# A change to a kernel

A Trainium2 kernel in raw Bass. Each change is traced through the code before it is run; then its result is given, and at the end why.

## The inputs

From the reference program:

~~~python
D_MODEL = 1024
BATCH = 1
SEQ = 1024
DEPTH = 2
CHUNK = 64
Q_BLOCK = 128
RMS_EPS = 1e-6
N_BUCKETS = 32
MAX_DISTANCE = 128
A_HEADS = 4
A_HEAD_DIM = 64
A_V_DIM = 2 * A_HEAD_DIM
A_WIDTH = A_HEADS * A_V_DIM
B_HEADS = 8
B_HEAD_DIM = 64
B_WIDTH = B_HEADS * B_HEAD_DIM
IDX_HEADS = 8
IDX_DIM = 64
TOPK_MAX = 256
BIAS_HEADS = A_HEADS + B_HEADS
L0_WIDTH = A_WIDTH + B_WIDTH
L0_SIZES = (A_HEADS * 2 * A_HEAD_DIM, A_HEADS * 2 * A_HEAD_DIM, A_WIDTH,
            B_WIDTH, B_HEAD_DIM, B_HEAD_DIM,
            IDX_HEADS * IDX_DIM, IDX_DIM, IDX_HEADS,
            L0_WIDTH)
L0_COLS = sum(L0_SIZES)
C_HEADS = 16
C_NOPE = 64
C_ROPE = 32
C_V = 64
Q_LORA = 384
KV_LORA = 256
C_WIDTH = C_HEADS * C_V
ROPE_THETA = 10000.0
L1_SIZES = (Q_LORA, KV_LORA, C_ROPE, C_WIDTH)
L1_COLS = sum(L1_SIZES)
N_EVEN = (DEPTH + 1) // 2
N_ODD = DEPTH // 2
DEPTH_2 = 1
HEAD_DIM = 64
MIX_WIDTH = D_MODEL
ATTN_WIDTH = MIX_WIDTH // 2
FOURIER_WIDTH = MIX_WIDTH - ATTN_WIDTH
Q_PER_KV = 4
def setup_inputs(seed=0):
    out = dict(first_inputs(seed))
    for name, value in second_inputs(seed + 1).items():
        if name != "x":
            out[name + "_2"] = value
    return out
def setup_inputs(seed=0):
    import zlib
    import numpy as np
    out = dict(_drawn_inputs(seed))
    spreads = {}
    factors = {'e_norm': 3.543,
     'e_lam_k1': 5.14,
     'e_lam_q2': 5.408,
     'e_subln': 7.591,
     'o_norm': 8.0,
     'o_q_norm': 8.0,
     'o_kv_norm': 8.0,
     'final_norm': 2.769,
     'rel_bias_2': 4.604,
     'b_ada_2': 3.554,
     'norm_mix_g_2': 8.0,
     'norm_ffn_g_2': 8.0,
     'b_fourier_2': 8.0,
     'q_norm_g_2': 8.0,
     'k_norm_g_2': 8.0,
     'sink_2': 8.0}
    for name, (base, spread) in spreads.items():
        noise = np.random.default_rng([zlib.crc32(name.encode()), seed]).standard_normal(out[name].shape)
        drawn = base * np.exp(spread * noise) if base else spread * noise
        out[name] = __import__('jax').numpy.asarray(drawn.astype(out[name].dtype))
    for name, factor in factors.items():
        out[name] = (out[name] * factor).astype(out[name].dtype)
    return out
~~~

## The kernel

This version passes the check below. Parts that the changes do not touch are left out, as marked.

~~~python
import math
from contextlib import ExitStack
import numpy as np
import concourse.bass as bass
from concourse import mybir
F32 = mybir.dt.float32
F32R = mybir.dt.float32r
I32 = mybir.dt.int32
U32 = mybir.dt.uint32
BF16 = mybir.dt.bfloat16
ALU = mybir.AluOpType
ACT = mybir.ActivationFunctionType
# ... lines 13 to 15 left out
D = 1024
NB = SEQ // P
# ... lines 18 to 32 left out
class Core:
    def __init__(self, nc, ctx):
        self.nc, self.ctx = nc, ctx
        self.scope = ctx
        self.taken = []
    def sb(self, name, shape, dtype=F32):
        return self.scope.enter_context(self.nc.sbuf_tensor(name, shape, dtype))
    def sem(self, name):
        self.taken.append(self.nc.alloc_semaphore(name=name))
        return self.taken[-1]
# ... lines 43 to 52 left out
class Chain:
    def __init__(self, core, name):
        self.sem, self.n, self.eng = core.sem(name), 0, None
# ... lines 56 to 65 left out
class Tables:
    def __init__(self, k, a, t, onehot, band, lamv, lamp):
        self.nc, self.a, self.t, self.onehot, self.band, self.lamv, self.lamp = k.nc, a, t, onehot, band, lamv, lamp
        self.tab1 = k.sb("tab1", [32, 12])
        self.tab2 = k.sb("tab2", [32, 8])
        self.far = k.sb("tab_far", [12, 1])
        self.lamd = k.sb("lamd", [P, 4])
        self.ident_in = k.sem("tb_ident_in")
        self.in_, self.lam_in, self.pe_ = k.sem("tb_in"), k.sem("tb_lam_in"), k.sem("tb_pe")
        self.dot, self.ex, self.ready = k.sem("tb_dot"), k.sem("tb_exp"), k.sem("tb_rows")
        self.link = Chain(k, "tb_chain")
# ... lines 77 to 83 left out
    def load_lambda(self, e):
        for i, n in enumerate(("e_lam_q1", "e_lam_k1", "e_lam_q2", "e_lam_k2")):
# ... lines 86 to 92 left out
        nc, link, ps, rows_ = self.nc, self.link, self.t.ps, self.t.bias_rows
        link.eng = e
# ... lines 95 to 99 left out
        nc, link = self.nc, self.link
# ... lines 101 to 110 left out
        nc, link, neg = self.nc, self.link, self.t.neglam
# ... lines 112 to 114 left out
class Norm:
    BUFS = 3
    def __init__(self, k, tag, t, src, gain, hT, ndim=D, keep=None, banks=range(4), xbuf=None, junk=None):
# ... lines 118 to 126 left out
        self.junk = k.sb(f"{tag}_junk", [P, ndim])[:] if junk is None else junk
# ... lines 128 to 134 left out
        self.scaled = k.sem(f"{tag}_scaled")
        self.turned, self.moved = k.sem(f"{tag}_turned"), k.sem(f"{tag}_moved")
        self.link = Chain(k, f"{tag}_chain")
# ... lines 138 to 146 left out
    def act(self, e, b):
# ... lines 148 to 155 left out
        self.nc.scalar.activation(self.junk, self.X(b), ACT.Square, accum_out=self.stat[:, 0, col]).then_inc(self.squares, 1)
# ... lines 157 to 159 left out
    def dve(self, e):
        for _ in self.dve_steps(e):
            pass
    def dve_steps(self, e):
        nc, link, stat = self.nc, self.link, self.stat
        link.eng = e
        nc.vector.memset(self.eps[:], EPS).then_inc(self.eps_set, 1)
        e.wait_ge(self.g_in, 16)
        for b in range(NB):
            e.wait_ge(self.root, b + 1)
            link(nc.vector.reciprocal(stat[:, 2, b:b + 1], stat[:, 1, b:b + 1]))
            nc.vector.tensor_scalar(self.X(b), self.X(b), stat[:, 2, b:b + 1], None, ALU.mult).then_inc(self.scaled, 1)
# ... lines 172 to 175 left out
    def move(self, e, b):
        for i, (c, n) in enumerate(self.parts):
# ... lines 178 to 182 left out
    def pe(self, e, b):
        e.wait_ge(self.scaled, b + 1)
        for i, (c, n) in enumerate(self.parts):
# ... lines 186 to 192 left out
class SummedNorm:
    BANKS, NG = 4, 2
    def __init__(self, k, tag, t, src, gain, split, whole, xbuf, last, early, mod=None, twice=False, gain_ahead=None):
        self.early, self.ahead = early, gain_ahead
        self.nc, self.t, self.src, self.gain, self.split, self.whole = k.nc, t, src, gain, split, whole
        self.xbuf, self.last, self.mod, self.twice = xbuf, last, mod, twice
        self.x_in = k.sems(f"{tag}_xin", len(xbuf))
        self.gcol = gain_ahead.gain if gain_ahead else k.sb(f"{tag}_g", [P, KD])
        self.eps = k.sb(f"{tag}_eps", [P, 1])
        self.warm = k.sb(f"{tag}_warm", [P, 1])
        self.stat = k.sb(f"{tag}_stat", [P, 3, NB])
        self.g_in, self.eps_set, self.sums = k.sem(f"{tag}_gin"), k.sem(f"{tag}_eps"), k.sem(f"{tag}_sums")
        self.root, self.scaled = k.sem(f"{tag}_root"), k.sem(f"{tag}_scaled")
        self.turned, self.moved = k.sem(f"{tag}_turned"), k.sem(f"{tag}_moved")
        self.highs, self.done = k.sem(f"{tag}_highs"), k.sem(f"{tag}_lows")
        self.link = Chain(k, f"{tag}_chain")
# ... lines 209 to 228 left out
        V, link, t, stat = self.nc.vector, self.link, self.t, self.stat
        link.eng = e
        V.memset(self.eps[:], EPS).then_inc(self.eps_set, 1)
        first, second = t.sums[:, 0, 0:NB], t.sums[:, 1, 0:NB]
# ... lines 233 to 249 left out
    def dve_scale_first(self, e):
        e.wait_ge(self.early, 16)
        self.nc.vector.tensor_scalar(self.X(0), self.X(0), self.stat[:, 1, 0:1], None, ALU.mult).then_inc(self.scaled, 1)
    def act_scale(self, e, b):
        n = len(self.xbuf)
        e.wait_ge(self.x_in[b % n], 16 * (b // n + (b % n > 0)))
        self.nc.scalar.activation(self.X(b), self.X(b), ACT.Copy, scale=self.stat[:, 1, b:b + 1]).then_inc(self.scaled, 1)
    def pe(self, e, b):
        e.wait_ge(self.scaled, b + 1)
# ... lines 259 to 288 left out
class RowSums:
    def __init__(self, k, tag, t, junk, x=None, gain=None, gain_in=None):
        self.nc, self.t, self.junk, self.x, self.gain, self.gain_in = k.nc, t, junk, x, gain, gain_in
        self.squared, self.weighted = k.sem(f"{tag}_rows_squared"), k.sem(f"{tag}_rows_weighted")
    def square(self, out, rows, i, col):
        return self.nc.scalar.activation(out, rows, ACT.Square, accum_out=self.t.sums[:, i, col:col + 1])
    def act(self, e, at, m, i):
        y, col = at.y[m % 2][:], at.order[m]
        if self.gain is None:
            e.wait_ge(at.y_done, m + 1)
            self.square(self.junk[0], y, 0, col).then_inc(self.squared, 1)
# ... lines 300 to 305 left out
    def act_half(self, e, at, i):
# ... lines 307 to 311 left out
        self.square(self.junk[0][:, c], at.y[m % 2][:, c], 0, col)
        if self.gain is not None:
            e.wait_ge(self.weighted, m + i + 1)
            self.square(self.junk[1][:, c], self.x(m)[:, c], 1, col)
    def dve(self, e, at, m):
        if self.gain is not None:
            e.wait_ge(self.gain_in, 16)
            e.wait_ge(at.y_done, m + 1)
            self.nc.vector.tensor_tensor(self.x(m), at.y[m % 2][:], self.gain, ALU.mult).then_inc(self.weighted, 1)
# ... lines 321 to 325 left out
class Strip:
    def __init__(self, kind, n, loads, put, slot=None, tile=None, of=None):
        self.kind, self.n, self.loads, self.put, self.slot, self.tile, self.of = kind, n, loads, put, slot, tile, of
        self.wide = -(-n // P)
        self.groups = {"T": 2 * self.wide, "K": NB, "X": 2}[kind]
# ... lines 331 to 334 left out
class Projection:
    def __init__(self, k, tag, t, hT, kc, strips, wbuf, banks, norm=None, sequence=None):
        self.k, self.t, self.hT, self.kc, self.strips, self.w, self.banks = k, t, hT, kc, strips, wbuf, banks
        self.norm = norm
        self.w_in = k.sems(f"{tag}_win", len(wbuf))
        self.made = k.sem(f"{tag}_made")
        self.put = k.sem(f"{tag}_put")
        self.sequence = sequence or [(i, j) for i, s in enumerate(strips) for j in range(s.groups)]
        self.turn = {item: g for g, item in enumerate(self.sequence)}
        self.slot = [i % 2 if s.slot is None else s.slot for i, s in enumerate(strips)]
        self.end = [1 + max(self.turn[i, j] for j in range(s.groups)) for i, s in enumerate(strips)]
        self.loaded, self.free, seen, free = [], [], [0] * len(wbuf), [0] * len(wbuf)
        for s, slot, end in zip(strips, self.slot, self.end):
            seen[slot] += 16 * len(s.loads)
            self.loaded.append(seen[slot])
            self.free.append(free[slot])
            free[slot] = end
# ... lines 352 to 357 left out
    def sp(self, e, after=(), before=None):
# ... lines 359 to 428 left out
class FirstWeights:
    def __init__(self, k, tag, w, rooms, gain):
        self.w, self.rooms, self.came = w, rooms, k.lasting_sems(f"{tag}_first_in", 2)
        self.gain, self.gain_in = gain, k.lasting_sems(f"{tag}_gain_in", 1)[0]
# ... lines 433 to 436 left out
class SplitProjection(Projection):
    def __init__(self, k, tag, t, strips, wide, raw, banks, norm, high_at, sequence=None, first=None):
        self.first = first
        high = [k.sb(f"{tag}_wh{i}", [P, KD, n], F32R) for i, n in enumerate(wide)]
        Projection.__init__(self, k, tag, t, None, KD, strips, high, banks, norm, sequence)
        self.raw, self.high_at = raw, high_at
        self.low = [k.sb(f"{tag}_wl{i}", [P, KD, n], F32R) for i, n in enumerate(wide)]
        self.raw_in, self.highs, self.lows = k.sems(f"{tag}_raw_in", 2), k.sem(f"{tag}_w_highs"), k.sem(f"{tag}_w_lows")
# ... lines 445 to 465 left out
    def act_high(self, e, i):
# ... lines 467 to 469 left out
        for half in range(2):
            self.act_high_half(e, i, half)
    def act_high_half(self, e, i, half):
        n, slot = self.strips[i].n, self.slot[i]
        if self.first is None:
            e.wait_ge(self.raw_in[half], 16 * (i + 1))
        elif i:
            e.wait_ge(self.raw_in[half], 16 * i)
        else:
            e.wait_ge(self.first.came[half], 16)
        self.k.nc.scalar.activation(self.w[slot][:, half * KD // 2:(half + 1) * KD // 2, 0:n], self.room(i, half),
                                    ACT.Copy).then_inc(self.highs, 1)
    def room(self, i, half):
# ... lines 483 to 486 left out
    def pool_low_first(self, e):
# ... lines 488 to 490 left out
        self.k.nc.gpsimd.tensor_tensor(self.low[0][:, part, 0:n], self.room(0, 1), self.w[0][:, part, 0:n].bitcast(F32),
                                       ALU.subtract).then_inc(self.lows, 1)
    def dve_low_half(self, e, i, half):
        n, slot = self.strips[i].n, self.slot[i]
        part = slice(half * KD // 2, (half + 1) * KD // 2)
        e.wait_ge(self.highs, 2 * i + half + 1)
        self.k.nc.vector.tensor_tensor(self.low[slot][:, part, 0:n], self.room(i, half),
                                       self.w[slot][:, part, 0:n].bitcast(F32), ALU.subtract).then_inc(self.lows, 1)
    def dve_rows(self, e):
        norm = self.norm
        norm.dve_roots(e)
        norm.dve_scale_first(e)
        if self.first is not None:
            self.dve_low_half(e, 0, 0)
        for b in range(NB):
            norm.dve_move(e, b)
            if b < 2 and self.first is None:
                self.dve_low_half(e, 0, b)
            norm.dve_low(e, b)
            if b in (5, 6):
# ... lines 511 to 521 stand in the diff
        elif len(item) == 1:
            self.norm.act_high(e, item[0])
            if item[0] + 2 < NB:
                self.norm.act_scale(e, item[0] + 2)
        else:
            self.act_group(e, *item)
        if item in self.high_at:
            self.act_high(e, self.high_at[item])
    def pe_group(self, e, i, j):
        s, g, slot = self.strips[i], self.turn[i, j], self.slot[i]
        bank = self.banks[g % len(self.banks)]
        e.wait_ge(self.norm.done, s.needs(j))
        if g >= len(self.banks):
            e.wait_ge(self.put, g - len(self.banks) + 1)
        for c in range(KD):
            if c % (KD // 2) == 0:
# ... lines 538 to 546 left out
            for n, (lhs, rhs) in enumerate(products):
# ... lines 548 to 569 left out
class GateTurnedSpill:
    def __init__(self, k, tag, gateT_d, tile=None):
        self.nc = k.nc
        self.tile = tile or [k.sb(f"{tag}_g{i}", [P, 512])[:] for i in range(2)]
        self.ready = k.sem(f"{tag}_gready")
        self.stored = k.lasting_sems(f"{tag}_gst", 2)
        self.gateT_d = gateT_d
# ... lines 577 to 594 left out
class Map:
    def __init__(self, lhsT, rhs, width, adds, sink=None, stage=None):
        self.lhsT, self.rhs, self.width, self.adds, self.sink, self.stage = lhsT, rhs, width, adds, sink, stage
class Pair:
    def __init__(self, block, maps, values, chunk=None, joined=False, out=None, after=None):
        self.block, self.maps, self.values, self.chunk, self.joined = block, maps, values, chunk, joined
        self.out, self.after = out, after
        self.width = maps[0].width
        self.nk = self.width // P
        self.groups = [(c, min(4, self.nk - c)) for c in range(0, self.nk, 4)]
        self.sides = (0,) if joined else (0, 1)
class Turn:
    def __init__(self, n, engine, moved, slot, used):
        self.n, self.bank, self.engine, self.moved, self.slot, self.used = n, 4 + n % 2, engine, moved, slot, used
class PairAttention:
    def __init__(self, k, tag, t, pairs, scale, tiled, lhs_out, w_out, w_in, gate_in, add_end, q_ready=None, mover=None,
# ... lines 611 to 617 left out
        sb, sem = k.sb, k.sem
# ... lines 619 to 638 left out
        self.link = Chain(k, f"{tag}_dve_chain")
# ... lines 640 to 642 left out
        for u, pair in enumerate(pairs):
# ... lines 644 to 719 left out
    def pe_sum(self, e, u):
# ... lines 721 to 728 left out
        for g, (c, n) in enumerate(pair.groups):
# ... lines 730 to 882 left out
        nc, link, st, pair = self.k.nc, self.link, self.stat, self.pairs[u]
# ... lines 884 to 886 left out
        S, top, far = self.S(u, side), st[:, 0, s], None
# ... lines 888 to 913 left out
        nc, link, st, pair = self.k.nc, self.link, self.stat, self.pairs[u]
# ... lines 915 to 960 left out
        self.link.eng = e
# ... lines 962 to 1014 left out
class OutSplit:
    FIRST = KD // 2
    def __init__(self, k, t, first, fixed, still):
        self.nc, self.t = k.nc, t
        self.first_high, self.first_low = first
        self.fixed, (self.fixed_h, self.fixed_l) = fixed, still
        scope = k.scope
        self.high = k.sb("w_woh", [P, KD // 2, D], F32R)
        with ExitStack() as under:
            k.scope = under
            self.raw = k.sb("w_wo_raw", [P, KD // 2, D])
        k.scope = scope
        self.low = k.sb("w_wol", [P, KD // 2, D], F32R)
        self.mix_h, self.mix_l = (k.sb(f"w_mix{part}", [P, KD // 2, P], F32R) for part in "hl")
        self.raw_in, self.highs, self.lows = k.sems("w_raw_in", 2), k.sem("w_wo_highs"), k.sem("w_wo_lows")
        self.mix_highs, self.mix_lows = k.sem("w_mix_highs"), k.sem("w_mix_lows")
        self.fixed_highs, self.fixed_lows, self.fixed_used = k.sem("w_fixed_highs"), k.sem("w_fixed_lows"), k.sem("w_fixed_used")
# ... lines 1032 to 1034 left out
    def pe(self, e, n, h, c):
        first = c < self.FIRST
# ... lines 1037 to 1044 left out
        for part, (x, w) in enumerate(((xh, wh), (xh, wl), (xl, wh))):
# ... lines 1046 to 1068 left out
    def dve(self, e, at, u):
        if u < KD // 2:
            e.wait_ge(self.highs, u + 1)
            self.nc.vector.tensor_tensor(self.low[:, u, :], self.raw[:, u, :], self.high[:, u, :].bitcast(F32), ALU.subtract).then_inc(self.lows, 1)
        elif u % at.per == 0:
            self.dve_mix(e, at, u // at.per - 1)
        if u % at.per == at.per - 1:
            n = u // at.per
            e.wait_ge(self.fixed_highs, n + 1)
            self.nc.vector.tensor_tensor(self.fixed_l[:], self.fixed(at.order[n]), self.fixed_h[:].bitcast(F32), ALU.subtract).then_inc(self.fixed_lows, 1)
class RowLogits:
    TURN, COL, CONST = 2, 384, 256
    def __init__(self, k, a, t, gain, y):
# ... lines 1082 to 1092 left out
        self.junk, self.warm = k.sb("r_junk", [P, D]), k.sb("r_warm", [P, 1])
        self.g_in, self.ready, self.routed, self.squared = (k.sem(f"r_{n}") for n in ("g_in", "ready", "routed", "squared"))
        self.turned, self.act_moved, self.dve_moved = k.sem("r_turned"), k.sem("r_act_moved"), k.sem("r_dve_moved")
        self.link = Chain(k, "r_gain_chain")
# ... lines 1097 to 1104 left out
        self.link.eng = e
# ... lines 1106 to 1179 left out
    def square(self, e, b, part=slice(0, D), col=None):
        e.wait_ge(self.squared, b)
        col = self.place(b) if col is None else col
        return self.nc.scalar.activation(self.junk[:, part], self.y[b][:, part], ACT.Square, accum_out=self.t.sums[:, 1, col:col + 1])
# ... lines 1184 to 1201 left out
        for i in range(2):
            e.wait_ge(self.turned, i + 1)
            self.nc.scalar.activation(*self.moved(NB - 2, i, i), ACT.Copy).then_inc(self.act_moved, 1)
        self.square(e, NB - 2).then_inc(self.squared, 1)
        self.nc.scalar.activation(self.warm[:], self.t.ident[:, 0:1], ACT.Sqrt)
        e.wait_ge(self.turned, 3)
        self.nc.scalar.activation(*self.moved(NB - 1, 2, 0), ACT.Copy).then_inc(self.act_moved, 1)
        self.square(e, NB - 1, slice(0, 512))
        e.wait_ge(*at.ended(1))
        self.square(e, NB - 1, slice(512, D), NB)
    def dve_end(self, e):
        e.wait_ge(self.turned, 4)
        self.nc.vector.tensor_copy(*self.moved(NB - 1, 3, 1)).then_inc(self.dve_moved, 1)
def offset_bias(tensor_ap, heads, first, n):
    return bass.AP(tensor_ap.tensor, heads[0] * P * REL_LEN + REL_ZERO - first,
# ... lines 1217 to 1223 stand in the diff
    SEL_AT[_b] = _at
    _at += (_b + 1) * P
SEL_LEN = _at
EARLY0, EARLY1 = 1664, 776
def layer0(k, a, t):
    with ExitStack() as persist:
        k.scope = persist
        t.bias_rows = k.sb("bias_rows", [P, REL_LEN])
        with ExitStack() as first:
            k.scope = first
            early = IndexRoom(k)
        k.scope = persist
        kaT = k.sb("kaT", [P, A_HEADS, SEQ])
        qbT = k.sb("qbT", [P, B_HEADS // 2, SEQ])
        qaT = k.sb("qaT", [P, A_HEADS, SEQ])
# ... lines 1239 to 1242 left out
        sel = k.sb("sel", [P, SEL_LEN])
        with ExitStack() as proj:
            k.scope = proj
            gate = layer0_project(k, a, t, early, qaT, kaT, va, qbT, kb, vw, sel, bias)
        return layer0_attend(k, a, t, qaT, kaT, va, qbT, kb, vw, sel, bias, gate)
class IndexRoom:
    def __init__(self, k):
        self.qiT = k.sb("qiT", [P, 4, SEQ])
        self.ki = k.sb("ki", [P, 1, SEQ])
        self.turned = k.sb("l0_turned", [P, SEQ])
        self.relu = [k.sb(f"l0_relu{i}", [P, SEQ]) for i in range(2)]
        self.slot = [k.sb(f"l0_w2{part}", [P, KD, 256], F32R) for part in "hl"]
        self.key_high = k.sb("l0_wkh", [P, KD, 72], F32R)
        self.eps, self.warm = k.sb("n0_eps", [P, 1]), k.sb("n0_warm", [P, 1])
        self.stat = k.sb("n0_stat", [P, 3, NB])
        k.sb("l0_kb_rest", [P, SEQ - KD * 72 - 40])
        self.x = [k.sb(f"l0_x{i}", [P, D]) for i in range(2)]
        self.key_low = k.sb("l0_wkl", [P, KD, 72], F32R)
# ... lines 1261 to 1273 stand in the diff
        for j, b in enumerate(self.blocks):
            self.link.note(self.nc.vector.tensor_scalar(self.junk[j], self.score(sel, b), least(j), 0.0, op, ALU.add,
                                                        accum_out=self.count[:, j:j + 1]))
        self.link.wait()
    def dve(self, sel):
        nc, link = self.nc, self.link
        value = lambda j: self.value[:, j:j + 1]
        self.reach(sel, lambda j: 0.0, ALU.is_ge)
        link(nc.vector.tensor_scalar(self.turn, self.count, TOPK - 0.5, -1.0, ALU.is_lt, ALU.mult))
        link(nc.vector.tensor_scalar(self.key, self.turn, 1 << 30, None, ALU.bitwise_xor))
        for bit in reversed(range(31)):
            self.reach(sel, value, ALU.is_ge)
            link(nc.vector.tensor_scalar(self.turn, self.count, TOPK - 0.5, float(1 << bit), ALU.is_lt, ALU.mult))
            link(nc.vector.scalar_tensor_tensor(self.key, self.turn, 1 << bit >> 1, self.key, ALU.bitwise_xor, ALU.bitwise_xor))
        self.reach(sel, value, ALU.is_gt)
        link(nc.vector.tensor_scalar(self.least, self.count, -2.0, 2.0 * TOPK, ALU.mult, ALU.add))
        for j, b in enumerate(self.blocks):
            score, same, over = self.score(sel, b), self.junk[j], self.room[:, 0:(b + 1) * P]
# ... lines 1292 to 1295 left out
            nc.vector.tensor_scalar(score, score, NEG, None, ALU.mult).then_inc(self.found, 1)
class SplitNorm:
    NG = 2
    def __init__(self, k, t, src, gain, room):
        self.nc, self.t, self.src, self.gain, self.x = k.nc, t, src, gain, room.x
        self.gains, self.junk = room.relu[0][:], room.turned[:]
        self.split = [k.sb(f"l0_hT{part}", [P, KD, SEQ], F32R) for part in "hl"]
        self.eps, self.warm, self.stat = room.eps, room.warm, room.stat
        self.x_in = k.sems("n0_xin", len(self.x))
        self.g_in, self.eps_set, self.squares, self.root = k.sem("n0_gin"), k.sem("n0_eps"), k.sem("n0_sq"), k.sem("n0_root")
        self.scaled, self.turned = k.sem("n0_scaled"), k.sem("n0_turned")
        self.highs, self.done = k.sem("n0_highs"), k.sem("n0_lows")
        self.link = Chain(k, "n0_chain")
# ... lines 1309 to 1317 left out
    def act_square(self, e, b):
# ... lines 1319 to 1325 left out
        self.nc.scalar.activation(self.junk, self.X(b), ACT.Square, accum_out=self.stat[:, 0, col]).then_inc(self.squares, 1)
# ... lines 1327 to 1329 left out
    def dve_scale(self, e, b):
# ... lines 1331 to 1334 left out
        self.nc.vector.scalar_tensor_tensor(self.X(b), self.X(b), self.stat[:, 2, b:b + 1], self.gains,
                                            ALU.mult, ALU.mult).then_inc(self.scaled, 1)
    def pe(self, e, b):
        e.wait_ge(self.scaled, b + 1)
# ... lines 1339 to 1360 left out
class SplitStrips:
    BANKS = range(4, 8)
    def __init__(self, k, t, norm, strips, slots, raw, own, sequence):
        self.k, self.t, self.norm, self.strips, self.slots, self.raw = k, t, norm, strips, slots, raw
        self.turn = {item: g for g, item in enumerate(sequence)}
        weighted = [i for i, s in enumerate(strips) if s.kind != "X"]
        self.place = {i: n for n, i in enumerate(weighted)}
        self.room = {i: n for n, i in enumerate(i for i in weighted if i not in own)}
        self.own = own
        self.earlier = {i: max((x for x in self.room if x < i), default=None) for i in self.room}
        end = [1 + max(self.turn[i, j] for j in range(s.groups)) for i, s in enumerate(strips)]
        self.free = {i: max((end[x] for x in weighted if x < i and strips[x].slot == strips[i].slot), default=0) for i in weighted}
        self.raw_in, self.own_in = k.sems("l0_raw_in", 2), k.sem("l0_own_in")
        self.made, self.put, self.highs, self.lows = (k.sem(f"l0_{n}") for n in ("made", "put", "w_highs", "w_lows"))
# ... lines 1375 to 1386 left out
    def act_high(self, e, i):
# ... lines 1388 to 1390 left out
        for half in range(2):
# ... lines 1392 to 1394 left out
            else:
                e.wait_ge(self.raw_in[half], 16 * (self.room[i] + 1))
# ... lines 1397 to 1403 left out
    def pe_group(self, e, i, j):
# ... lines 1405 to 1417 left out
        for c in range(KD):
# ... lines 1419 to 1429 left out
            for n, (lhs, rhs) in enumerate(products):
# ... lines 1431 to 1436 left out
class GateStrips:
    def __init__(self, k, tile, gateT_d):
        self.nc, self.tile, self.gateT_d = k.nc, tile, gateT_d
        self.ready, self.stored = k.sem("l0_gready"), k.lasting_sems("l0_gst", 2)
# ... lines 1441 to 1455 left out
            e.dma_start(self.gateT_d[4 * half:4 * half + 4, :, c, :].rearrange("j p n -> p j n"),
                        self.tile[n % 2].rearrange("p (j n) -> p j n", n=P)).then_inc(self.stored[n % 2], 16)
    def wait_stored(self, e):
        for i in range(2):
            e.wait_ge(self.stored[i], 16 * NB)
def layer0_project(k, a, t, early, qaT, kaT, va, qbT, kb, vw, sel, bias):
    nc = k.nc
    qiT, ki, relu = early.qiT, early.ki, early.relu
    W = a["e_w_in"][0]
    col = lambda c, n: [(0, W[:, c:c + n])]
    tables = Tables(k, a, t, sel[0:32, 0:REL_LEN], sel[0:8, REL_LEN:2 * REL_LEN], sel[:, 1024:1280].rearrange("p (i n) -> p i n", n=A_DIM), sel[:, 1280:1344])
    norm = SplitNorm(k, t, a["x"][0], a["e_norm"], early)
    slots = [[k.sb(f"l0_w{i}{part}", [P, KD, 256], F32R) for part in "hl"] for i in range(2)]
    slots += [early.slot, [early.key_high, early.key_low]]
    raw = [k.sb(f"l0_raw{i}", [P, KD // 2, 256]) for i in range(2)]
# ... lines 1471 to 1477 stand in the diff
    b_in, rel_out, weighed = k.sem("l0_bias_in"), k.sems("l0_rel_out", 2), k.sem("l0_weighed")
    work = [(b, h) for b in SEL_BLOCKS for h in range(8)]
    def rows_to_dram(e):
        e.wait_ge(tables.ready, 2)
        e.dma_start(t.rel_rows_d[0:12], t.bias_rows[0:12, :]).then_inc(rows_sent, 16)
        e.dma_start(t.rel_rows_d[12:20], t.bias_rows[32:40, :]).then_inc(rows_sent, 16)
    def spread_rows(e, n):
        table, h = divmod(4 * n, 12)
        e.wait_ge(rows_sent, 32)
        e.dma_start((t.rel1_d, t.rel2_d)[table][h:h + 4],
                    t.rel_rows_d[4 * n:4 * n + 4, :].unsqueeze(1).broadcast_to([4, P, REL_LEN])).then_inc(rel_out[table], 16)
    def rows_out(e):
        e.wait_ge(rows_sent, 32)
    VA0, KI, QI0, QI1, VA1, KB, QA0, QA1, G0, G1, KA0, KA1, QB0, QB1, G2, G3, WI, VB = range(18)
    strips = [
# ... lines 1493 to 1497 left out
        Strip("T", P, col(2048, P), put_twice(nc, kb, 64, early.turned), 2),
# ... lines 1499 to 1509 left out
        Strip("X", 64, [], put_turned(nc, vw, 0, 64), 2, early.turned, KB),
# ... lines 1511 to 1528 left out
    pr = SplitStrips(k, t, norm, strips, slots, raw, {KI: early.key_raw}, [x for what, x in sequence if what == "group"])
    def dve_add(e, n):
        score, part = sel[:, SEL_AT[SMALL]:SEL_AT[SMALL] + (SMALL + 1) * P], relu[n % 2][:, 0:(SMALL + 1) * P]
        e.wait_ge(cut, n + 1)
        if n == 0:
            e.wait_ge(pr.put, pr.turn[WI, 0] + 1)
            link(nc.vector.tensor_scalar(minus[:], vw[:, SMALL, 64:72], -1.0, None, ALU.mult))
            nc.vector.tensor_scalar(score, part, minus[:, 0:1], None, ALU.mult).then_inc(used, 1)
        else:
            e.wait_ge(used, n)
            nc.vector.scalar_tensor_tensor(score, part, minus[:, n:n + 1], score, ALU.mult, ALU.add).then_inc(used, 1)
# ... lines 1540 to 1545 left out
        nc.scalar.activation(part, part, ACT.Copy, scale=vw[:, b, 64 + h:65 + h]).then_inc(weighed, 1)
    def pool_add(e, n):
        b, h = work[n]
        score, part = sel[:, SEL_AT[b]:SEL_AT[b] + (b + 1) * P], relu[n % 2][:, 0:(b + 1) * P]
# ... lines 1550 to 1555 left out
    with ExitStack() as s:
        block = s.enter_context(nc.Block())
        @block.sync
        def _(e):
# ... lines 1560 to 1573 left out
            rows_to_dram(e)
            pr.load(e, VA1)
            pr.load(e, KB)
            pr.load(e, QA0)
            for n, i in enumerate((QA1, G0, G1, KA0)):
                spread_rows(e, n)
                pr.load(e, i)
            spread_rows(e, 4)
            gate.store(e, 0)
            pr.load(e, KA1)
            gate.store(e, 1)
            pr.load(e, QB0)
            pr.load(e, QB1)
            pr.load(e, G2)
            pr.load(e, G3)
# ... lines 1589 to 1595 stand in the diff
        @block.gpsimd
        def _(e):
            for what, n in sequence:
                if what == "high":
                    pr.pool_low(e, n)
                if what == "logits" and n >= 8:
                    if n == 8:
                        e.wait_ge(tables.ready, 2)
                        e.wait_ge(tables.dot, 1)
                    pool_add(e, n)
            e.wait_ge(b_in, 16)
            nc.gpsimd.memset(bias[0:CHUNK, :, P + CHUNK:2 * P], NEG)
            e.wait_ge(rel_out[1], 32)
        @block.tensor
        def _(e):
# ... lines 1611 to 1667 left out
        def _(e):
            link.eng = norm.link.eng = e
            ROUNDS = lambda b: (P if b == SMALL else TOPK) // 8
            def hide(b):
                width = (b + 1) * P
                score = sel[:, SEL_AT[b]:SEL_AT[b] + width]
                e.wait_ge(used, 8 * (SEL_BLOCKS.index(b) + 1))
                link(nc.vector.memset(score[0:64, width - CHUNK:width], -NEG if b == SMALL else NEG))
                return score
            def top_k(b):
                score, few = hide(b), b == SMALL
                line = score[:, ::-1] if few else score
                for _ in range(ROUNDS(b)):
                    link(nc.vector.max(best[:], line))
                    link(nc.vector.match_replace(line, best[:], line, TAKEN))
                link(nc.vector.tensor_scalar(score, score, TAKEN / 2, NEG, ALU.is_lt if few else ALU.is_gt, ALU.mult))
            nc.vector.memset(norm.eps[:], EPS).then_inc(norm.eps_set, 1)
            norm.dve_scale(e, 0)
            norm.dve_scale(e, 1)
            for b in range(NB):
                norm.dve_low(e, b)
                if b == 0:
                    tables.dve_rows(e)
                if b + 2 < NB:
                    norm.dve_scale(e, b + 2)
            tables.dve_dots(e)
            for n in range(8):
                dve_add(e, n)
# ... lines 1696 to 1706 stand in the diff
    with ExitStack() as scope:
        k.scope = scope
        wo = k.sb("l0_wo", [P, KD, D])
        xb = [k.sb(f"l0_xb{i}", [P, D]) for i in range(2)]
        gT = k.sb("l0_gT", [P, KD, P])
        subln = k.sb("l0_subln", [P, 1])
        sq = k.sb("l0_sq", [P, A_V])
        ms = k.sb("l0_ms", [P, 4, A_HEADS])
        w_in, gain_in = k.sem("l0_wo_in"), k.sem("l0_subln_in")
        x_in = k.sems("l0_x_in", 2)
        g_in = k.sems("l0_g_in", 2)
        squared, done, gained, ops = k.sem("l0_squared"), k.sem("l0_pool_done"), k.sem("l0_gained"), 0
        order = [0, NB - 1, *range(1, NB - 1)]
        early = k.lasting_sems("l0_early", 1)[0]
        def near(h, b):
# ... lines 1722 to 1751 left out
        for n, b in enumerate(order):
# ... lines 1753 to 1759 left out
            for c in range(B_HEADS // 2):
                maps = []
                for i, r in enumerate(halves):
                    adds = [near(A_HEADS + 2 * c + i, b)]
                    if b in SEL_AT:
                        adds.append((0, sel[:, SEL_AT[b]:SEL_AT[b] + w]))
# ... lines 1766 to 1776 left out
        first = FirstWeights(k, "l1", a["o_w_in"][0][:, 0:n], first_rooms, t.next_gain)
# ... lines 1778 to 1780 left out
        def _(e):
# ... lines 1782 to 1786 left out
            for n, b in enumerate(order):
# ... lines 1788 to 1796 left out
            e.dma_start(early_rows, t.x1_d[order[0] * P:(order[0] + 1) * P, :]).then_inc(early, 16)
# ... lines 1798 to 1821 left out
        at.early, at.early_rows, at.first = early, early_rows, first
        return at
def layer1(k, a, t, before):
    nc = k.nc
    KQ, KK = Q_LORA // P, KV_LORA // P
    with ExitStack() as persist:
# ... lines 1828 to 1832 left out
        early = Ahead(k, a, raw)
        with ExitStack() as proj:
            k.scope = proj
            gate = layer1_project(k, a, t, proj, lat, qlT, klT, raw, early, before)
        k.scope = persist
        return layer1_attend(k, a, t, lat, qlT, klT, raw, gate, early)
class Ahead:
    def __init__(self, k, a, raw):
        self.nc, self.a = k.nc, a
        self.cos, self.sin = (k.sb(f"h_{n}", [P, NB, C_ROPE // 2]) for n in ("cos", "sin"))
        self.c = k.sb("ada_c", [P, KD])
        flat = [x[:].rearrange("p c n -> p (c n)") for x in raw]
        self.wqr = flat[0][:, 0:3 * 512].rearrange("p (c n) -> p c n", n=512)
        self.wv = flat[1].rearrange("p (c n) -> p c n", n=C_HEADS * C_V)
        self.rope_in, self.wqr_in, self.wv_in = k.sem("h_rope_in"), k.sem("h_wqr_in"), k.sem("h_wv_in")
        self.c_in, self.silu = k.sem("ada_c_in"), k.sem("ada_silu")
# ... lines 1849 to 1863 left out
def layer1_project(k, a, t, scope, lat, qlT, klT, raw, early, before):
# ... lines 1865 to 1871 left out
    norm = SummedNorm(k, "n1", t, t.x1_d, a["o_norm_col"], hT, whole, [before.early_rows, *xbuf], before.order[NB - 1], before.early,
# ... lines 1873 to 1875 left out
    nq = Norm(k, "nq", t, None, a["o_q_norm_col"], qlT, Q_LORA, lat[:, :, 0:Q_LORA], junk=flat[1][:, 0:Q_LORA])
    nkv = Norm(k, "nkv", t, None, a["o_kv_norm_col"], klT, KV_LORA, lat[:, :, Q_LORA:Q_LORA + KV_LORA], junk=flat[1][:, 512:512 + KV_LORA])
# ... lines 1878 to 1885 left out
    with ExitStack() as s:
        block = s.enter_context(nc.Block())
        @block.sync
        def _(e):
# ... lines 1890 to 1892 left out
            early.load_tables(e)
            gate.store(e, 0)
            e.wait_ge(pr.lows, 2 * G1 + 1)
            early.load_rope_weights(e)
            e.wait_ge(pr.lows, 2 * G1 + 2)
            early.load_value_weights(e)
# ... lines 1899 to 1926 left out
        def _(e):
# ... lines 1928 to 1939 left out
            early.act(e)
    return gate
class Modulation:
    PARTS = 16
    BANK, COL = 6, 256
    def __init__(self, k, a, t, early):
        self.nc, self.t, self.W, self.bias = k.nc, t, a["w_ada_2"][0], a["b_ada_2_col"]
        self.n = 6 * D // self.PARTS
        self.steps = self.PARTS * KD // 2
        self.w = [k.sb(f"ada_w{i}", [P, 2, self.n]) for i in range(2)]
        self.acc = [k.sb(f"ada_acc{i}", [P, self.n]) for i in range(2)]
        self.c, self.silu = early.c, early.silu
        self.b_col = k.sb("ada_bcol", [P, 6 * KD])
        self.ones = k.sb("ada_ones", [P, 1])
        self.w_in = k.sems("ada_in", 2)
        self.done, self.ops = k.sem("ada_done"), 0
        self.b_in, self.one = k.sem("ada_b_in"), k.sem("ada_one")
        self.whole, self.summed = k.sem("ada_whole"), k.sem("ada_summed")
# ... lines 1958 to 1996 left out
    def dve(self, e):
        e.wait_ge(self.b_in, 16)
        e.wait_ge(self.summed, self.PARTS)
        self.nc.vector.tensor_tensor(self.t.mod[:], self.t.ps[:, self.BANK, self.COL:self.COL + 6 * KD], self.b_col[:], ALU.add)
class HeadPairs:
    def __init__(self, k, a, t, lat, qlT, klT, raw, gate, early):
        self.k, self.nc, self.a, self.t, self.gate = k, k.nc, a, t, gate
        self.cos, self.sin, self.rope_in, self.wqr_in, self.wv_in = early.cos, early.sin, early.rope_in, early.wqr_in, early.wv_in
        sb, sem = k.sb, k.sem
        flat = lambda x: x[:].rearrange("p c n -> p (c n)")
        room, self.qlT, self.klT = flat(lat), qlT, klT
        self.lat = lat
        ql, kl, raw0, raw1 = flat(qlT), flat(klT), flat(raw[0]), flat(raw[1])
        self.p = [room[:, i * SEQ:(i + 1) * SEQ] for i in range(4)]
        self.rot = room[:, 0:4 * 2 * P].rearrange("p (i n) -> p i n", i=4)
        self.gT = room[:, 4 * SEQ:5 * SEQ].rearrange("p (j n) -> p j n", n=P)
        self.over = [room[:, 5 * SEQ + i * P:5 * SEQ + (i + 1) * P] for i in range(2)]
# ... lines 2014 to 2021 left out
        self.room = [raw0[:, 0:D], raw0[:, D:2 * D], raw1[:, 0:D], raw1[:, D:2 * D]]
        self.x = self.room[2:]
# ... lines 2024 to 2058 left out
        self.y_stored, self.early = k.lasting_sems("h_y_stored", 2), k.lasting_sems("h_early", 1)[0]
        self.early_rows, self.order = raw0[:, EARLY1:EARLY1 + D], list(range(NB))
        self.link = Chain(k, "h_dve_chain")
# ... lines 2062 to 2121 left out
    def load_wo(self, e, i):
# ... lines 2123 to 2126 left out
        e.dma_start(self.room[i % 4], self.a["o_w_o"][0][i * P:(i + 1) * P, :]).then_inc(self.wo_in[i % 4], 16)
    def sp(self, e):
# ... lines 2129 to 2150 left out
        for m in range(NB):
# ... lines 2152 to 2157 left out
            if m == 1:
                e.dma_start(self.early_rows, t.x2_d[0:P, :]).then_inc(self.early, 16)
    def group_bank(self, g):
        return g % 4 if g < 22 else 6 + g % 2
    def pe_group(self, e, g, products):
# ... lines 2163 to 2167 left out
        for i, (lhs, rhs) in enumerate(products):
# ... lines 2169 to 2190 left out
    def pe_project(self, e, f, bank):
# ... lines 2192 to 2196 left out
        if i < 4:
# ... lines 2198 to 2200 left out
            for j in range(n):
                wh, wl = (self.w_split[:, 2 * (c % 2) + part, (first + j) * P:(first + j + 1) * P] for part in range(2))
                for m, (lhs, rhs) in enumerate(((wh, xh), (wh, xl), (wl, xh))):
# ... lines 2204 to 2210 left out
    def pe_scores(self, e, u):
# ... lines 2212 to 2224 left out
        for n, (c0, c1) in enumerate(parts):
            for i, (lhs, rhs) in enumerate(products):
# ... lines 2227 to 2245 left out
    def pe_sum(self, e, u, ada):
# ... lines 2247 to 2254 left out
        for g, (c, m) in enumerate(self.groups(u)):
# ... lines 2256 to 2265 left out
    def pe_out(self, e, m, h, chunks=range(NB)):
# ... lines 2267 to 2271 left out
        for c in chunks:
# ... lines 2273 to 2275 left out
            for i, (lhs, rhs) in enumerate(((mh, wh), (mh, wl), (ml, wh))):
# ... lines 2277 to 2374 left out
    def act_square(self, of, i, col, cols=None):
        junk = self.t.ps[:, 4 - 4 * i:6 - 4 * i, :].rearrange("p b n -> p (b n)")[:, cols] if cols else self.t.ps[:, 4:6, :].rearrange("p b n -> p (b n)")
        return self.nc.scalar.activation(junk, of, ACT.Square, accum_out=self.t.sums[:, i, col:col + 1])
# ... lines 2378 to 2494 left out
    def rotate(self, x, c, s, out, tmp):
        V, link, h = self.nc.vector, self.link, C_ROPE // 2
        x1, x2 = x[:, :, 0:h], x[:, :, h:]
        for i, (y, z) in enumerate(((x1, c), (x2, s), (x1, s))):
# ... lines 2499 to 2503 left out
        V, link, st = self.nc.vector, self.link, self.stat
# ... lines 2505 to 2550 left out
        self.link.eng = e
# ... lines 2552 to 2630 left out
    def pool(self, e, ada):
# ... lines 2632 to 2637 left out
        for i in range(NB):
# ... lines 2639 to 2641 left out
            pool.tensor_copy(self.wo[0][i], self.room[i % 4]).then_inc(self.wo_high, 1)
            e.wait_ge(self.wo_high, i + 1)
            pool.tensor_tensor(self.wo[1][i], self.room[i % 4], self.wo[0][i].bitcast(F32), ALU.subtract).then_inc(self.wo_low, 1)
        for i in range(52, ada.steps):
            ada.step(e, i)
def layer1_attend(k, a, t, lat, qlT, klT, raw, gate, early):
    with ExitStack() as scope:
        k.scope = scope
        at = HeadPairs(k, a, t, lat, qlT, klT, raw, gate, early)
        ada = Modulation(k, a, t, early)
# ... lines 2652 to 2669 left out
class ModulationRows:
    NM = 6 * KD
    def __init__(self, k, t):
        self.nc, self.t = k.nc, t
        self.m_row = k.sb("mod_rows", [self.NM, P])
        self.turned, self.moved, self.out = (k.sem(f"mod_{n}") for n in ("turned", "moved", "out"))
# ... lines 2676 to 2685 left out
def mixing(k, a, t, ufT, qtok, gain, before):
    with ExitStack() as persist:
# ... lines 2688 to 2697 left out
        room = [x[:].rearrange("p c n -> p (c n)") for x in raw]
        bd = [x.rearrange("p (q i n) -> p q i n", q=4, i=2) for x in (room[0][:, 0:1024], room[0][:, 1024:2048], room[1][:, 0:1024])]
        with ExitStack() as inner:
            k.scope = inner
            mixing_project(k, a, t, inner, before, ufT, qtok, v, qT, kk, raw, bd, room[1][0:64, 1024:1792], bcol)
# ... lines 2703 to 2718 left out
def mixing_project(k, a, t, scope, before, ufT, qtok, v, qT, kk, raw, bd, small, bcol):
# ... lines 2720 to 2722 left out
    norm = SummedNorm(k, "nm", t, t.x2_d, a["norm_mix_g_2_col"], hT,
                      [ufT[:, i, :].rearrange("p (c n) -> p c n", n=P) for i in (1, 2)],
                      [before.early_rows, *(qT[:, i, :] for i in (0, 1, 3)), *(kk[:, i, :] for i in range(2))], before.order[NB - 1], before.early,
# ... lines 2726 to 2745 left out
    chan = small[:, 0:2 * P].rearrange("p (i n) -> p i n", n=P)
    wf = small[:, 2 * P:2 * P + 512]
# ... lines 2748 to 2750 left out
    link = Chain(k, "f_chain")
# ... lines 2752 to 2826 left out
    def _(e):
        link.eng = e
# ... lines 2829 to 2839 left out
        for x, parts in zip(bd, (((0, 1.0), (1, 1.0)), ((1, -1.0), (0, 1.0)), ((1, 1.0), (0, -1.0)))):
            for i, (of, sign) in enumerate(parts):
# ... lines 2842 to 2863 left out
def fourier_stage(k, a, t, ufT, yfT, bd, bcol, load_next, next_out, router):
    nc, ps = k.nc, t.ps
    PAIRS, QUARTER = 4, SEQ // 4
    with ExitStack() as scope:
# ... lines 2868 to 2878 left out
        def _(e):
            for i, n in enumerate(("c_seq_cos", "c_seq_sin")):
# ... lines 2881 to 2891 left out
        def _(e):
            def channels(p):
                for r in range(4):
# ... lines 2895 to 2898 left out
                    for b in range(2):
                        for i, (j, x) in enumerate(terms):
# ... lines 2901 to 2946 left out
def window_attend(k, a, t, yfT, qT, kk, v, keep, bias, first, g1, sink, w_in, b_in, router):
    nc = k.nc
    with ExitStack() as scope:
# ... lines 2950 to 2952 left out
        scaled, normed = k.sem("w_scaled"), k.sem("w_normed")
        pairs = []
        for b in range(NB):
# ... lines 2956 to 2958 left out
            for c in range(W_HEADS // 2):
                kv = 2 * c // (W_HEADS // W_KV)
                maps = []
                for i, h in enumerate((2 * c, 2 * c + 1)):
# ... lines 2963 to 2966 left out
        def add_end(e, b, y):
            nc.gpsimd.tensor_tensor(y[:], y[:], g1[:], ALU.mult).then_inc(scaled, 1)
            e.wait_ge(scaled, b + 1)
# ... lines 2970 to 3025 left out
def experts(k, a, t, ufT, qtok, gain, keep, at):
    with ExitStack() as persist:
# ... lines 3028 to 3031 left out
        room = qtok[:].rearrange("p c n -> p (c n)")
        gathered = k.sem("x_gathered")
        def gather(x):
            k.nc.gpsimd.indirect_dma_start(room[:, 0:D], None, t.xn_d, bass.IndirectOffsetOnAxis(ap=token[:, x:x + 1], axis=0)).then_inc(gathered, 16)
        router_stage(k, a, t, keep, at, gate_w, token, weights, gather)
        weights.raw.append(ufT[:].rearrange("p c n -> p (c n)").rearrange("p (k n) -> p k n", n=FF))
        expert_stage(k, a, t, gate_w, token, gain, weights, room, gather, gathered)
class ExpertWeights:
# ... lines 3040 to 3042 left out
    def __init__(self, k, a):
        self.nc = k.nc
        self.mats = [a["w_gate_2"][0], a["w_up_2"][0], a["w_down_2"][0]]
        self.N = 6 * EXPERTS
        self.raw = [k.sb(f"x_raw{i}", [P, self.HK, FF])[:] for i in range(self.SLOTS)]
        self.k = k
        self.w = [[k.sb(f"x_w{i}{part}", [P, self.HK, FF], F32R) for part in "hl"] for i in range(self.SLOTS)]
        self.w_in = k.sems("x_w_in", self.RAWS)
        self.high_made = k.sem("x_w_high")
        self.split = k.sem("x_w_split")
        self.used = k.sem("x_w_used")
# ... lines 3054 to 3083 left out
def router_stage(k, a, t, keep, at, gate_w, token, weights, gather):
    nc, ps = k.nc, t.ps
    E, HALF = EXPERTS, NB // 2
    with ExitStack() as scope:
# ... lines 3088 to 3099 left out
        x_out, summed, root, scaled = k.sem("r_x_out"), k.sem("r_summed"), k.sem("r_root"), k.sem("r_scaled")
        sub, ex, soft, turned, chosen, listed, told = (k.sem(f"c_{n}") for n in ("sub", "exp", "soft", "turned", "chosen", "listed", "told"))
        link = Chain(k, "r_chain")
# ... lines 3103 to 3113 left out
        def _(e):
            for b in range(NB):
                e.wait_ge(scaled, b + 1)
# ... lines 3117 to 3135 left out
        def _(e):
# ... lines 3137 to 3142 left out
            for b in range(NB):
                i = RowLogits.place(b)
                nc.scalar.activation(keep[b], keep[b], ACT.Copy, scale=stat[:, 1, i:i + 1]).then_inc(scaled, 1)
# ... lines 3146 to 3183 left out
def expert_stage(k, a, t, gate_w, token, gain, weights, room, gather, gathered):
# ... lines 3185 to 3190 left out
    with ExitStack() as scope:
        k.scope = scope
        xg, h, yo = (room[:, i * D:(i + 1) * D] for i in range(3))
        xf = room[:, 3 * D:4 * D].rearrange("p (c n) -> p c n", n=P)
# ... lines 3195 to 3200 left out
        small, scattered = k.sem("x_small"), k.sem("x_scattered")
# ... lines 3202 to 3208 left out
        def _(e):
            e.dma_start(g2[:], t.mod_d[5 * D:6 * D].unsqueeze(0).broadcast_to([P, D])).then_inc(small, 16)
# ... lines 3211 to 3244 left out
        def _(e):
# ... lines 3246 to 3263 left out
            def chunk(x, lhs, m, bank, i, c):
                n = weights.at(x, m) + i
                high, low = w[n % SLOTS]
                for j, (l, r) in enumerate(((lhs[0], high), (lhs[0], low), (lhs[1], high))):
# ... lines 3268 to 3305 left out
            def last_down():
                n = weights.at(LAST, DOWN)
                e.wait_ge(silu, LAST + 1)
                for half in range(2):
                    cols = slice(half * 512, (half + 1) * 512)
                    for i in range(2):
# ... lines 3312 to 3314 left out
                        for c in range(HK):
                            for j, (l, r) in enumerate(((last_hT[0], high), (last_hT[0], low), (last_hT[1], high))):
# ... lines 3317 to 3381 left out
        def _(e):
# ... lines 3383 to 3409 left out
            def result(x):
# ... lines 3411 to 3413 left out
                else:
                    e.wait_ge(small, 16)
# ... lines 3416 to 3479 left out
    norm = 1 / math.sqrt(64 * SEQ)
# ... lines 3481 to 3523 left out
~~~

## The check

Each version is built for the chip and then run in the instruction-level simulator with its race detector on. The run must end, and the outputs must be finite and agree with the reference within bounds. A version can fail by a data race, a semaphore race, a deadlock, NaN or inf, wrong values, a read of memory that it has not written, or a refusal by the build. The simulator fills memory that was never written with NaN and refuses most reads of bytes that still belong to an earlier tile. The race detector takes semaphore waits and drains, with what follows from them, as order. Queue order serves between TensorE's matmuls and transposes, except in the row-tile case below; on another engine it does not order a compute instruction's write after an earlier compute instruction's read, whatever the distance. It also counts as data races, when nothing orders them, two engines on one PSUM bank and 32-partition quadrant, reads included; two matmuls from different row tiles of one tiling mode into one bank and quadrant; and two Pool instructions in which different Q7 cores both read or both write the same 16 partitions, the cores being counted from each operand's start partition. A wait on an engine's compute instruction covers its earlier compute instructions. Most reads of SBUF or PSUM bytes last written under another tensor's name are refused, padding included.

## Change 1, to the kernel above

~~~diff
--- before.py
+++ after.py
@@ -511,11 +511,14 @@
                 self.dve_low_half(e, 1, b - 5)
     def act_item(self, e, item):
         if item == (0,):
-            self.act_high_half(e, 0, 0)
             if self.first is not None:
+                self.act_high_half(e, 0, 0)
                 self.act_high_half(e, 0, 1)
+            e.wait_ge(self.norm.scaled, 1)
+            self.norm.act_scale(e, 1)
+            if self.first is None:
+                self.act_high_half(e, 0, 0)
             self.norm.act_high(e, 0)
-            self.norm.act_scale(e, 1)
             if self.first is None:
                 self.act_high_half(e, 0, 1)
             self.norm.act_scale(e, 2)
@@ -1217,7 +1220,7 @@
                    [[REL_LEN - 1, P], [P * REL_LEN, len(heads)], [1, n]])
 SEL_BLOCKS = range(TOPK // P, NB)
 SMALL = TOPK // P
-BY_BITS = (NB - 2, NB - 1)
+BY_BITS = ((NB - 4, NB - 3), (NB - 2, NB - 1))
 SEL_AT = {}
 _at = 0
 for _b in SEL_BLOCKS:
@@ -1261,13 +1264,13 @@
         self.x.append(self.relu[1])
         self.key_raw = self.ki[:, 0, 0:KD * 72].rearrange("p (k n) -> p k n", n=72)
 class Threshold:
-    def __init__(self, k, blocks, link, junk, room, small):
+    def __init__(self, k, blocks, link, junk, room, small, found):
         self.nc, self.link, self.blocks, self.room = k.nc, link, blocks, room
         n, at = len(blocks), [sum((b + 1) * P for b in blocks[:j]) for j in range(len(blocks) + 1)]
         self.junk = [junk[:, at[j]:at[j + 1]] for j in range(n)]
         self.count, self.least, turn, key = (small[:, i * n:i * n + n] for i in range(4))
         self.turn, self.key, self.value = turn.bitcast(I32), key.bitcast(I32), key
-        self.found = k.sem("l0_found")
+        self.found = found
     def score(self, sel, b):
         return sel[:, SEL_AT[b]:SEL_AT[b] + (b + 1) * P]
     def reach(self, sel, least, op):
@@ -1471,7 +1474,8 @@
     gate = GateStrips(k, [t.bias_rows[:], k.sb("l0_gate", [P, 512])[:]], t.gateT_d)
     link = Chain(k, "l0_dve")
     best, minus = k.sb("l0_best", [P, 8]), k.sb("l0_minus", [P, 8])
-    threshold = Threshold(k, BY_BITS, link, early.x[0][:, 16:].bitcast(BF16), early.x[1], minus)
+    found = k.sem("l0_found")
+    thresholds = [Threshold(k, blocks, link, early.x[0][:, 16:].bitcast(BF16), early.x[1], minus, found) for blocks in BY_BITS]
     last_sel = sel[:, SEL_AT[NB - 1]:SEL_AT[NB - 1] + SEQ]
     logits, cut, used = k.sem("l0_logits"), k.sem("l0_relu"), k.sem("l0_relu_used")
     rows_sent = k.sem("l0_rows_sent")
@@ -1589,7 +1593,7 @@
             e.wait_ge(rel_out[0], 48)
             e.wait_ge(norm.turned, NB * norm.NG)
             e.wait_ge(pr.made, pr.turn[KI, 1] + 1)
-            e.wait_ge(threshold.found, len(BY_BITS))
+            e.wait_ge(found, sum(map(len, BY_BITS)))
             e.dma_start(bias[:, :, :], offset_bias(t.rel1_d, range(12), P, 2 * P)).then_inc(b_in, 16)
             gate.store(e, 2)
             gate.store(e, 3)
@@ -1696,11 +1700,14 @@
             top_k(SMALL)
             tables.dve_lambda(e)
             for b in SEL_BLOCKS[1:]:
-                if b not in BY_BITS:
+                if b < BY_BITS[0][0]:
                     top_k(b)
-            for b in BY_BITS:
-                hide(b)
-            threshold.dve(sel)
+            for n, threshold in enumerate(thresholds):
+                for b in threshold.blocks:
+                    hide(b)
+                if n:
+                    e.wait_ge(found, len(BY_BITS[0]))
+                threshold.dve(sel)
     return gate
 def layer0_attend(k, a, t, qaT, kaT, va, qbT, kb, vw, sel, bias, gate):
     nc = k.nc
~~~

### Trace

1. The diff, hunk by hunk.
- Hunk 1, `SplitProjection.act_item`, item `(0,)`: `norm.act_scale(e, 1)` moves ahead of `norm.act_high(e, 0)`, behind a new `e.wait_ge(self.norm.scaled, 1)`. With `first is None`, `act_high_half(e, 0, 0)` moves behind it. Touches `scaled`, `x_in[1]`, `X(1)`, `stat[:, 1, 1:2]`, `highs`, `raw_in[0]`.
- Hunk 2: `BY_BITS` becomes `((4, 5), (6, 7))`, NB being 8.
- Hunk 3: `Threshold` takes `found` as an argument.
- Hunk 4: one `l0_found`; two `Threshold` objects share `early.x[0][:, 16:]` as junk, `early.x[1]` as room and `minus` as small.
- Hunk 5: the SP wait on `found` before the `bias` DMA rises from 2 to 4.
- Hunk 6: `top_k` is kept for b < 4. Blocks 4, 5 and then 6, 7 go through `hide` and `threshold.dve`, with `wait_ge(found, 2)` before the second `dve`.

2. Who increments `scaled` in `SummedNorm`? `dve_scale_first` does on DVE for block 0, and `act_scale` on ScalarE for blocks 1 to 7. `pe` waits `scaled >= b + 1`. If `act_scale(e, 1)` could finish before the DVE scale, PE's wait for 1 could be met by either increment. The new `e.wait_ge(self.norm.scaled, 1)` closes this: ScalarE has made no increment on `scaled` at that point, so only the DVE one meets it.
- Value 1 is DVE, 2 is `act_scale(1)`, 3 is `act_scale(2)`.
- Item `(1,)` issues `act_scale(3)` for value 4, and item `(5,)` issues `act_scale(7)` for value 8.
- All later increments come from one engine, so each of PE's waits names one increment.

3. Does the moved `act_scale(e, 1)` read finished data? It reads `self.stat[:, 1, 1:2]`. `dve_rows` runs `norm.dve_roots(e)` before `norm.dve_scale_first(e)`, and a wait on an engine's compute instruction covers its earlier compute instructions. The wait on `scaled` therefore orders the read after every DVE write in `dve_roots`. The body of `dve_roots` is left out; any ScalarE write of `stat` there keeps its place before item `(0,)`, since the diff does not move it.
For `X(1)`, the wait is `x_in[1 % n] >= 16 * (1 // n + 1)`, which is 16, the first load of slot 1. The write to `X(1)` is read by PE only after `scaled >= 2`.

4. Can the new ScalarE wait close a cycle? The DVE increment needs `dve_roots` and `early >= 16`. With `first` set, both `act_high_half` calls still precede the wait, and the old code reached `act_high(e, 0)` next, which depends on PE turning block 0 and so on the same increment. With `first is None`, `act_high_half(e, 0, 0)` now follows the wait. Its printed consumer is `dve_low_half(e, 0, 0)`, inside the loop after `dve_scale_first`, so DVE reaches its increment without it.
`x_in[1]` is now awaited before `act_high(e, 0)` and before half 0. A cycle would need SP to hold the first load of slot 1 behind a result of those. The SP order is left out; a first load into a slot has no earlier use in this norm to wait for.

5. Counts on `highs`. The projection's `highs` still gets half 0 then half 1, so `wait_ge(self.highs, 2 * i + half + 1)` gives 1 and 2 as before. The norm's own `highs` is a separate semaphore whose order 0, 1, 2 is unchanged.

6. Shapes for blocks (4, 5). TOPK is 256, so `SEL_BLOCKS` is 2 to 7 and SMALL is 2. Widths are 640 and 768, `at` = 0, 640, 1408. The junk holds 1008 fp32, which is 2016 bf16, enough for 1408 and for the old 896 + 1024 = 1920. `room[:, 0:768]` fits 1024 columns. With n = 2, `count`, `least`, `turn`, `key` fill columns 0 to 7 of `minus`. `SEL_AT` is 0, 384, 896, 1536, 2304, 3200. The test `b < BY_BITS[0][0]` leaves `top_k(3)` only. No tensor and no semaphore is added.

7. Who writes these bytes before the first read? `reach` writes `junk[j]` and `count[:, j]`, then `turn` is made from `count`, `key` from `turn`, `least` from `count`. Each is written under its own tensor's name before it is read. The scores are guarded by `hide`: `used >= 8 * (index + 1)` gives 24 and 32 for blocks 4 and 5, the waits `top_k` made before, then 40 and 48.

8. The first threshold now starts earlier, after `used >= 32` instead of 48. Does it overwrite live data?
- `minus` is read by `dve_add` for n = 0 to 7. `hide(SMALL)` waits `used >= 8`, the eighth of those DVE instructions, so the write to `count` is ordered.
- `x[0]` and `x[1]` held rows 6 and 7 (three slots, `x[2]` being `relu[1]`). Their readers are ScalarE's square, the DVE scale and PE's turn. DVE runs `norm.dve_low(e, b)` for all b up to 7 first; that step makes the low part of what PE turned, so it lies downstream of those reads. Its wait lines are left out.
- `relu[0]` and `relu[1]`, still in use by `pool_add` for blocks 6 and 7, are not touched by the threshold.
- `[:, 16:]` leaves the first 16 columns of `x[0]` alone, as before.
- `sel[:, 0:1344]` served the tables; block 4 spans 896 to 1535, and its scores were already built there by Pool behind `tables.ready` and `tables.dot`.

9. Reuse between the two thresholds on DVE. Queue order does not order a write after an earlier read on this engine. The first threshold's tail reads `junk`, `room`, `least` and `value` (partly in lines left out) and ends each block with `tensor_scalar(score, score, NEG, None, ALU.mult).then_inc(self.found, 1)`. The second's `reach` writes `junk[0]` over columns 0 to 895. `e.wait_ge(found, len(BY_BITS[0]))` waits for 2, the last instruction of block 5, and covers all earlier DVE instructions. The `hide(6)` and `hide(7)` memsets issued before that wait write `sel` from 2304 on, disjoint from blocks 4 and 5, which end at 2303.

10. Counts on `found`. Four increments, all DVE. DVE waits for 2 before issuing the third; SP waits for 4, which is `sum(map(len, BY_BITS))`. The `bias` DMA thus follows both thresholds. Pool waits `b_in` only after its `pool_add` loop, so `used` reaches 48 without `found`, and no cycle forms there.

11. Values. Blocks 4 and 5 have at least 576 visible keys per row after `hide`, above 256, so the bit search finds a real 256th score. The hidden columns hold NEG in both methods. The kept set is the top 256, with the tie handling in the lines left out, written in terms of `b` and `(b + 1) * P`. Every slice printed scales with b.

12. Weighing. No printed line yields a certain fault. The riskiest new access is the second threshold's write to the shared junk, room and `minus`, closed by `e.wait_ge(found, len(BY_BITS[0]))`. Next is the early `act_scale(e, 1)`, closed by `e.wait_ge(self.norm.scaled, 1)`. What remains is the unprinted SP order around `x_in[1]` (a deadlock) and unprinted users of `early.x` (a race). The version is expected to pass.

Verdict before the run: it passes the check (chance of passing: 80 in 100).

### Result

The version passed the check.

## Why change 1 passed

A near version failed with a data race:

~~~text
RaceCondition: Single-core race (core 0)
READ(n1_stat) without proper synchronization with prior op WRITE(n1_stat) which is DVE instruction #1306, but this READ is only synchronized with DVE instructions through #1305.
Prior Instruction I-8582 : DVE Reciprocal wait:S[n1_root]>=1 out=[dt.float32@n1_stat_set+8:[[24, 128], [1, 8]]] in=[dt.float32@n1_stat_set:[[24, 128], [1, 8]]]  update:S[n1_chain]++1
Current Instruction I-9802 : ACT Activation wait:S[n1_xin1]>=16 out=[dt.float32@n1_x1_set:[[1024, 128], [1, 1024]]] in=[dt.float32@n1_x1_set:[[1024, 128], [1, 1024]], 0, dt.float32@n1_stat_set+9:[[24, 128], [1, 1]], 0] func=ActivationFunctionType.Copy  update:S[n1_scaled]++1
~~~

From that version to this one:

~~~diff
--- before.py
+++ after.py
@@ -515,4 +515,5 @@
                 self.act_high_half(e, 0, 0)
                 self.act_high_half(e, 0, 1)
+            e.wait_ge(self.norm.scaled, 1)
             self.norm.act_scale(e, 1)
             if self.first is None:
~~~

The weakest place was the moved `self.norm.act_scale(e, 1)`, which reads `self.stat[:, 1, 1:2]` as its scale. Its own wait, on `x_in[1]`, covers only the row load. In the kernel before the change it followed `norm.act_high(e, 0)`, which likely waits on PE's turn of block 0, itself behind `scaled >= 1`; that body is left out.

The near version lacks `e.wait_ge(self.norm.scaled, 1)`. Its message shows I-9802 reading `n1_stat_set+9` (row 1, column 1: 8 + 1) while I-8582, the DVE reciprocal, writes 8 elements from `+8`. The reader was ordered only through DVE #1305; the write is #1306.

With the line, ScalarE waits for the increment in `dve_scale_first`, which `dve_rows` issues after `norm.dve_roots(e)`. The reciprocal's line is left out, but `dve_scale_first` itself reads `self.stat[:, 1, 0:1]`, element `+8` of that write, and the race is gone once this one wait is added. The rule is the check's: a wait on an engine's compute instruction covers its earlier compute instructions. The Trainium skill, "Trainium Architecture — The Big Picture", states that engines synchronize only through semaphores, so an unordered read could take a stale scale on a chip (not run).

The second risk, the shared junk, room and `minus`, is held by `e.wait_ge(found, len(BY_BITS[0]))`, value 2; its removal was not run.

The trace in hindsight. Step 3 decided it: it tied the read of `stat[:, 1, 1:2]` to the wait on `scaled`, the pair that the near run names. Step 12 ranked this second.

Step 4 says "Its printed consumer is `dve_low_half(e, 0, 0)`"; PE's `pe_group` likely reads `self.w` too, in lines left out, so that list rested on printed code alone. 

Steps 3, 4, 8, 9 and 11 rested on left-out lines: `dve_roots`, the body of `norm.act_high`, the SP order, `dve_low`, the threshold's tail with its tie handling. The pass settles, for the simulator, the deadlock doubt around `x_in[1]`, the unprinted users of `early.x`, and the values of blocks 4 and 5. Whether step 2's semaphore race arises without the wait was not reported; the data race was.

To carry over. When an instruction moves ahead of another on its engine, list the orders it inherited from the waits it now precedes, and find a wait for each operand, per-partition scale included. A wait on the data load does not cover a statistic written by another engine, unless the load was itself issued behind a wait that follows from that write, or by the engine that made the write behind an explicit drain.
